# A change to a kernel

A Trainium2 kernel in Tile. Each change is traced through the code before it is run; then its result is given, and at the end why.

## The inputs

From the reference program:

~~~python
D_MODEL = 1024
BATCH = 1
SEQ = 256
DEPTH = 1
MEM_LEN = 256
D_CONV = D_MODEL
CONV_KERNEL = 31
D_SHORT = D_MODEL
SHORT_KERNEL = 3
D_POOL = D_MODEL
POOL_WINDOWS = (2, 4, 8, 16)
N_POOL_GROUPS = 4
POOL_GROUP = D_POOL // N_POOL_GROUPS
N_BRANCHES = 3
D_IN_PROJ = 2 * D_CONV + 3 * D_SHORT + D_POOL + N_BRANCHES * D_MODEL
N_XHEADS = 4
XHEAD_DIM = D_MODEL // N_XHEADS
N_EXPERTS = 32
TOP_K = 4
D_EXPERT = D_MODEL
SWIGLU_LIMIT = 7.0
SWIGLU_ALPHA = 1.702
EXPERT_BLOCK = 128
DEEPNORM_ALPHA = float((2 * DEPTH) ** 0.25)
DEEPNORM_BETA = float((8 * DEPTH) ** -0.25)
LN_EPS = 1e-5
DEPTH_2 = 2
HEAD_DIM = 64
N_SB_HEADS = 8
N_MOBA_HEADS = 8
N_ATT_HEADS = N_SB_HEADS + N_MOBA_HEADS
ATT_W = N_ATT_HEADS * HEAD_DIM
SB_QBLOCK = 128
MOBA_BLOCK = 256
MOBA_TOPK = 3
MOBA_QBLOCK = 32
N_RET_HEADS = 4
RET_DK = D_MODEL // N_RET_HEADS
RET_DV = 2 * RET_DK
RET_QK_W = N_RET_HEADS * RET_DK
RET_V_W = N_RET_HEADS * RET_DV
RET_CHUNK = 128
D_FF = -(-8 * D_MODEL // 768) * 256
def setup_inputs(seed=0):
    out = dict(first_inputs(seed))
    for name, value in second_inputs(seed + 1).items():
        if name != "x":
            out[name + "_2"] = value
    return out
def setup_inputs(seed=0):
    import zlib
    import numpy as np
    out = dict(_drawn_inputs(seed))
    spreads = {}
    factors = {'mem_ln_g': 4.962,
     'mem_ln_b': 2.891,
     'ln_a_b': 4.214,
     'b_a_out': 3.791,
     'b_gu': 8.0,
     'b_down': 8.0,
     'ret_gn_2': 2.883}
    for name, (base, spread) in spreads.items():
        noise = np.random.default_rng([zlib.crc32(name.encode()), seed]).standard_normal(out[name].shape)
        drawn = base * np.exp(spread * noise) if base else spread * noise
        out[name] = __import__('jax').numpy.asarray(drawn.astype(out[name].dtype))
    for name, factor in factors.items():
        out[name] = (out[name] * factor).astype(out[name].dtype)
    return out
~~~

## The kernel

This version passes the check below. Parts that the changes do not touch are left out, as marked.

~~~python
import math
from collections import deque
from contextlib import ExitStack
import numpy as np
import concourse.bass as bass
import concourse.tile as tile
from concourse import mybir
from concourse._compat import with_exitstack
F32 = mybir.dt.float32
F32R = mybir.dt.float32r
I32 = mybir.dt.int32
AF = mybir.ActivationFunctionType
# ... lines 13 to 15 left out
D = 1024
T = 256
NCH = 8
NE = 32
CAP = 64
DFF = 2816
NFF = DFF // 128
# ... lines 23 to 30 left out
HB = 3
# ... lines 32 to 37 left out
AHD = (0, 0, 0, 2)
# ... lines 39 to 70 left out
def _slices(w, cols):
    b = w[:, cols]
    return [b[k * 128:(k + 1) * 128] for k in range(b.shape[0] // 128)]
# ... lines 74 to 79 left out
def _blk(j):
    return slice(j * 256, (j + 1) * 256)
# ... lines 82 to 89 left out
def host_layout(inp):
    A = {k: np.asarray(v) for k, v in inp.items()}
# ... lines 92 to 97 left out
    for n, w in VECS:
# ... lines 99 to 101 left out
        elif n == "conv_b_w":
# ... lines 103 to 109 left out
    def wi(s, j):
        return _slices(win, slice(sec[s] * 1024 + j * 256, sec[s] * 1024 + j * 256 + 256))
# ... lines 112 to 118 left out
    for g in range(4):
        sl += _slices(A["pool_w"][0, g], slice(0, 256))
# ... lines 121 to 129 left out
    r["wpre"], _ = _pack(sl)
# ... lines 131 to 140 left out
    for rows in ((slice(512, 1024), slice(0, 512)) if FIRST else (slice(0, 512), slice(512, 1024))):
# ... lines 142 to 159 left out
    for rows in (slice(0, 1536), slice(1536, 2048)):
# ... lines 161 to 163 left out
    r["wpost"], _ = _pack(sl)
# ... lines 165 to 176 left out
    ci = np.empty((4, 16), np.float32)
    for g, w in enumerate((2, 4, 8, 16)):
        ci[g] = 1.0 / np.minimum(np.arange(16) + 1, w)
    cst.append(np.broadcast_to(ci.reshape(1, 64), (128, 64)))
    r["cst"] = np.ascontiguousarray(np.concatenate(cst, axis=1).astype(np.float32))
    pos = np.arange(T, dtype=np.float32)
    k = np.arange(128)
    q = np.arange(128)
    def tables(dim, rows):
        inv = (np.float32(10000.0) ** (-np.arange(0, dim, 2, dtype=np.float32) / np.float32(dim))).astype(np.float32)
        ang = (pos[:, None] * inv[None, :]).astype(np.float32)
        c, s = np.cos(ang).T, np.sin(ang).T
        rep = rows // c.shape[0]
        return np.tile(c, (rep, 1)), np.tile(s, (rep, 1))
    cm, sm = tables(64, 128)
    cr, sr = tables(256, 128)
    caus = np.where(k[:, None] >= q[None, :], 0.0, NEG)
    strict = (k[:, None] < q[None, :])
    parts = [cm, sm, caus, 0.0 * caus, caus, strict, later]
    r["cst2"] = np.ascontiguousarray(np.concatenate([p.astype(np.float32) for p in parts], axis=1))
    r["cst3"] = np.ascontiguousarray(np.concatenate([cr, sr], axis=1).astype(np.float32))
    parts = []
    for h in range(4):
        lg = np.log1p(-(2.0 ** (-5.0 - h)))
        d = q[None, :] - k[:, None]
        d0 = np.where(d >= 0, np.exp(lg * np.maximum(d, 0)), 0.0)
        d1 = np.exp(lg * (d + 128))
        parts += [d0 / 16.0, d1 / 16.0]
    r["dec"] = np.ascontiguousarray(np.concatenate([p.astype(np.float32) for p in parts], axis=1))
    return {n: np.ascontiguousarray(v) for n, v in r.items()}
INS = ["xT", "memT", "cols", "wpre", "wadb", "cb", "wpost", "rw", "rb", "wgu", "wdn", "bgu", "bdn", "cst", "cst2", "cst3", "cst4", "dec"]
class Weights:
    GR = 4
    def __init__(self, B, dram, share):
        self.B, self.dram, self.share = B, dram, share
        self.i = self.j = 0
        self.ready = deque()
        self.ins = ()
        self.raw = {}
        self.cur = None
        self.place = {}
        self.aside = 0
    def load(self, g, parts=None):
        if parts is None and (g in self.raw or g >= self.dram.shape[0]):
            return
        if g not in self.raw:
            self.raw[g] = self.B.raw.tile([128, 16, 256], F32, tag="raw", name="wraw")
        n = 4 if g == 0 else 1
        for i in parts or range(n):
            w = slice(16 * i // n, 16 * (i + 1) // n)
            self.B.nc.sync.dma_start(self.raw[g][:, w], self.dram[g][:, w])
    def split(self, eng=None):
        g, s = divmod(self.j, 16)
        self.load(g)
        nc = self.B.nc
        src = self.raw[g][:, s:s + self.GR, :]
        if self.aside and self.j // self.GR in self.aside:
            eng = nc.gpsimd
        if self.j in self.place:
            wh, wl = self.place.pop(self.j)
        else:
            wh = self.B.wp.tile([128, self.GR, 256], F32R, tag="wh", name="wh")
            wl = self.B.wp.tile([128, self.GR, 256], F32R, tag="wl", name="wl")
        self.ins = (nc.scalar.activation(wh, src, AF.Copy).ins,
                    (eng or nc.vector).tensor_tensor(wl, src, wh.bitcast(F32), op=ALU.subtract).ins)
        self.ready.append((wh, wl))
        self.j += self.GR
        if s + self.GR == 16:
            del self.raw[g]
    def prefetch(self, n, eng=None):
        while self.j < self.i + n * self.GR:
            self.split(eng)
    def next(self):
        k = self.i % self.GR
        if k == 0:
            if self.i == self.j:
                self.split()
            self.cur = self.ready.popleft()
        self.i += 1
# ... lines 256 to 261 stand in the diff
    B = Block()
    B.nc = nc
    B.tc = tc
    V, S, G, PE = nc.vector, nc.scalar, nc.gpsimd, nc.tensor
    cp = ctx.enter_context(tc.tile_pool(name="cp", bufs=1))
    B.raw = ctx.enter_context(tc.tile_pool(name="raw", bufs=RB))
    tp = ctx.enter_context(tc.tile_pool(name="tp", bufs=TP))
    ps = ctx.enter_context(tc.tile_pool(name="ps", bufs=4, space=PSUM))
    def tmp(shape=(128, 256), tag="t", dt=F32, bufs=None):
        return tp.tile(list(shape), dt, tag=tag, name="tmp_" + tag, bufs=bufs)
    def psum(shape, tag="mm", bufs=None):
        return ps.tile(list(shape), F32, tag=tag, name="ps_" + tag, bufs=bufs)
    X0 = cp.tile([128, NCH, T], F32, name="X0")
    cols = cp.tile([128, NCOL], F32, name="cols")
    cst = cp.tile([128, A["cst"].shape[1]], F32, name="cst")
    ones = cp.tile([128, 128], F32, name="ones")
    mean = cp.tile([128, 128], F32, name="mean")
    eps5 = cp.tile([128, 1], F32, name="eps5")
    eps6 = cp.tile([128, 1], F32, name="eps6")
    G.memset(eps5, 1e-5)
    G.memset(ones, 1.0)
    G.memset(mean, 1.0 / D)
    G.memset(eps6, 1e-6)
    o = 0
    def part(w):
        nonlocal o
        o += w
        return cst[:, o - w:o]
    ident, cinv = part(128), part(64)
    def col(name, c, w=1):
        return cols[:, COL[name] + c:COL[name] + c + w]
    S.activation(tmp((128, 1), tag="junk", bufs=2), eps5, AF.Sigmoid)
    wst = Weights(B, A["wpre"], 0)
    for h in range(2):
        nc.sync.dma_start(X0[:, 4 * h:4 * h + 4], A["xT"][:, 4 * h:4 * h + 4])
        wst.load(0, (range(1), range(1, 4))[h])
    nc.sync.dma_start(cols, A["cols"])
    bg = deque()
    def paced():
        es = ExitStack()
        for i in (*wst.ins, *also):
            es.enter_context(tc.issue_after(i))
        return es
    also = []
    def pump(n):
        if not bg:
            return
        with paced() if pace[0] else ExitStack():
            for _ in range(min(n, len(bg))):
                bg.popleft()()
    pace = [True]
    spare = [lambda: None]
    class Part:
        def __init__(self, st, XH, XL, width):
            self.st, self.XH, self.XL, self.width = st, XH, XL, width
            self.pts = [psum([128, width]) for _ in range(2)]
            self.k = 0
        def run(self, n):
            for k in range(self.k, self.k + n):
                wh, wl = self.st.next()
                for m in range(2):
                    w = slice(m * 128, m * 128 + 128)
                    PE.matmul(self.pts[m], wh[:, w], self.XH[:, k, :self.width], start=(k == 0), stop=False)
# ... lines 325 to 330 stand in the diff
        n = len(kcs)
        with ExitStack() as es:
            for i, kc in enumerate(kcs):
                wh, wl = st.next()
                if i in mid:
                    es.enter_context(tc.issue_after(mid[i]()))
                for m in range(2):
                    w = slice(m * 128, m * 128 + 128)
                    PE.matmul(pts[m], wh[:, w], XH[:, kc, :width], start=(i == 0), stop=False)
                    PE.matmul(pts[m], wh[:, w], XL[:, kc, :width], start=False, stop=False)
                    PE.matmul(pts[m], wl[:, w], XH[:, kc, :width], start=False, stop=(i == n - 1))
                if i % 4 == 3:
                    pump(taps // 2)
        if ahead:
            st.prefetch(ahead)
        def out():
            for m in range(2):
                evac(m, pts[m])
        if rest is None:
            out()
        else:
            rest.append(out)
        pump(taps % 2)
    def product_tok(st, XH, XL, kcs, evac, taps=0):
        spare[0]()
        pts = [psum([128, 256]) for _ in range(2)]
        n = len(kcs)
        for i, kc in enumerate(kcs):
            wh, wl = st.next()
            for t in range(2):
                x = slice(t * 128, t * 128 + 128)
                PE.matmul(pts[t], XH[:, kc, x], wh, start=(i == 0), stop=False)
                PE.matmul(pts[t], XH[:, kc, x], wl, start=False, stop=False)
                PE.matmul(pts[t], XL[:, kc, x], wh, start=False, stop=(i == n - 1))
            if i % 4 == 3:
                pump(taps // 2)
        for t in range(2):
            evac(t, pts[t])
    R8 = list(range(NCH))
    def broad(pool, tag):
        t = pool.tile([128, 2, NCH, T + 4], F32, tag=tag, name="wide")
        return t[:, 0].bitcast(F32R), t[:, 1].bitcast(F32R)
    def columns(H, L, *vs):
        for k, v in enumerate(vs):
            split(H[:, :, T + k], L[:, :, T + k], v)
    def scaled(H, L, c, x, g):
        i = S.activation(H[:, c, :T], x, AF.Copy, scale=g)
        V.scalar_tensor_tensor(L[:, c, :T], x, g, H[:, c, :T].bitcast(F32), op0=ALU.mult, op1=ALU.subtract)
        return i.ins
    def aside(p, n):
        a = tmp((128, 4), tag="aug", bufs=8)
        V.tensor_copy(a[:, :n], p[:, T:T + n])
        return a
    def split(dst_h, dst_l, src):
        return (S.activation(dst_h, src, AF.Copy).ins,
                V.tensor_tensor(dst_l, src, dst_h.bitcast(F32), op=ALU.subtract).ins)
    def behind(*ins):
        es = ExitStack()
        for i in ins:
            es.enter_context(tc.issue_after(i))
        return es
    def spread(dst, v, E):
        for t in range(2):
            d = tmp((128, 128))
            if E is S:
                i = S.activation(d, ident, AF.Copy, scale=v[:, t:t + 1])
            else:
                i = E.tensor_scalar(d, ident, v[:, t:t + 1], None, op0=ALU.mult)
            j = PE.matmul(dst[:, t * 128:t * 128 + 128], ones, d, start=True, stop=True)
        return j.ins
    class Stat:
        def __init__(self, center):
            self.center = center
            self.n = 0
            self.ins = None
            self.t = tp.tile([128, 2, T], F32, tag="stat", name="stat", bufs=2)
            self.late = []
        def add(self, r):
            n = self.n
# ... lines 410 to 415 left out
            elif n == 0:
# ... lines 417 to 426 left out
        def sums(self):
# ... lines 428 to 430 left out
            for i in range(1 + self.center):
                for t in range(2):
                    w = slice(128 * t, 128 * t + 128)
                    xs = [self.t[:, i, w]] + [x[i][:, w] for x in self.late]
                    for n, x in enumerate(xs):
                        i_ = PE.matmul(e[:, i, t:t + 1], x, mean[:, 0:1], start=(n == 0), stop=(n == 2))
            return i_.ins
        def roots(self, eps):
# ... lines 439 to 441 left out
            if self.center:
# ... lines 443 to 450 left out
                S.activation(mu, b, AF.Copy)
# ... lines 452 to 486 left out
    ADA = cp.tile([128, 96], F32, name="ADA")
# ... lines 488 to 491 left out
    def silu_c(pool, after=None):
# ... lines 493 to 498 left out
    def vector_ada(n=1):
        for _ in range(n):
# ... lines 501 to 507 left out
            with paced():
                if i < POOLED[where[0]]:
                    G.tensor_tensor(w[:, i, :], w[:, i, :], cbs[0], op=ALU.mult)
                    S.activation(w[:, i, :], w[:, i, :], AF.Copy, accum_out=ADA[:, k:k + 1])
# ... lines 512 to 518 left out
    rwx = cp.tile([128, NCH, 33], F32, name="rwx")
    rc = cp.tile([128, 2, NE], F32, name="rc")
    gain_ = cp.tile([128, 4, 8], F32, name="gain_")
    sc = cp.tile([128, NCH, 4], F32, name="sc")
    kc = cp.tile([128, 4], F32, name="kc")
    k12 = cp.tile([128, 2, NCH], F32, name="k12")
    mod = ADA.rearrange("p (l s c) -> p l s c", l=2, s=6)
    def gain(n):
        l, i = divmod(n, 2)
        V.scalar_tensor_tensor(gain_[:, n], mod[:, l, 1 + 3 * i], 1.0, col("norm_gains_2", 8 * n, 8), op0=ALU.add, op1=ALU.mult)
    def norm_constants():
# ... lines 530 to 535 left out
        PE.matmul(p, ones, sc, start=True, stop=True)
        V.tensor_reduce(kc, p.rearrange("p c k -> p k c"), axis=AX.X, op=ALU.add)
        V.tensor_scalar(kc[:, 3:4], kc[:, 3:4], 1e-6, None, op0=ALU.add)
# ... lines 539 to 559 left out
    with tc.tile_pool(name="wp", bufs=3, reuse_waits="tile") as wp:
# ... lines 561 to 565 left out
        def single(dt=F32):
            return cp.tile([128, NCH, T], dt, tag="z", name="z")
# ... lines 568 to 570 left out
        XH, XL = pair("A", F32R)
        for h in range(2):
            s = slice(4 * h, 4 * h + 4)
            split(XH[:, s], XL[:, s], X0[:, s])
# ... lines 575 to 577 left out
        def conv_ops(c):
# ... lines 579 to 583 left out
            def other(k):
                w = ap_[:, c, 2 + k:2 + k + T]
                t = tmp(tag="n", bufs=NB)
                S.activation(t, w, AF.Copy, scale=col("conv_a_w", c * 31 + k))
# ... lines 588 to 598 left out
        for j in range(4):
            a1 = []
            product(wst, XH, XL, R8, lambda m, p: a1.append(p), taps=TAPS[0])
# ... lines 602 to 606 left out
            product(wst, XH, XL, R8, glu, taps=TAPS[0])
# ... lines 608 to 610 left out
        pads = cp.tile([128, 3 * 544 + 516], F32, tag="z", name="pads")
# ... lines 612 to 614 left out
        for j in range(4):
            def pool_in(m, p, j=j):
                S.activation(up[:, m, 16:], p, AF.Identity, bias=col("b_in", 40 + 2 * j + m))
            product(wst, XH, XL, R8, pool_in, taps=TAPS[1])
# ... lines 619 to 635 left out
        for j in range(4):
# ... lines 637 to 641 left out
            product(wst, XH, XL, R8, gate_c, taps=TAPS[2])
            us = []
            def v_bc(m, p, j=j):
# ... lines 645 to 648 left out
                S.activation(u, q[:, 0:T], AF.Copy, scale=col("conv_b_w", c * 3))
# ... lines 650 to 652 left out
            product(wst, XH, XL, R8, v_bc, taps=TAPS[2])
# ... lines 654 to 658 left out
            product(wst, XH, XL, R8, gate_b, taps=TAPS[2])
        M = single()
        for g in range(4):
            def pw(m, p, g=g):
                c = 2 * g + m
                S.activation(M[:, c, :], p, AF.Copy, scale=col("pool_scale", c))
            product(wst, PH, PL, [2 * g, 2 * g + 1], pw, taps=TAPS[3])
        for j in range(4):
# ... lines 667 to 671 left out
            product(wst, XH, XL, R8, gcm, taps=TAPS[4])
        MT = B.raw.tile([128, NCH, T], F32, tag="raw", name="MT")
        nc.scalar.dma_start(MT, A["memT"])
        st = Stat(True)
        for c in range(NCH):
            st.add(MT[:, c, :])
        for j in range(4):
# ... lines 679 to 683 left out
            product(wst, XH, XL, R8, gate, taps=TAPS[5])
# ... lines 685 to 689 left out
            product(wst, YH, YL, R8, yb, taps=TAPS[6])
# ... lines 691 to 694 left out
        SG, KT = pair("D")
        for j in range(4):
            def ga(m, p, j=j):
                S.activation(SG[:, 2 * j + m, :], p, AF.Sigmoid, bias=col("b_in", 48 + 2 * j + m))
            product(wst, XH, XL, R8, ga, taps=TAPS[7])
        def keys(j):
            def kk(m, p):
                S.activation(KT[:, 2 * j + m, :], p, AF.Copy)
            product(wst, MH, ML, R8, kk, taps=TAPS[8])
        def vals(j):
            def vv(t, p):
                S.activation(VT[:, j, t, :], p, AF.Copy)
            product_tok(wst, MH, ML, R8, vv, taps=TAPS[8])
# ... lines 708 to 710 left out
        pump(1000)
# ... lines 712 to 716 left out
        spare[0] = early
# ... lines 718 to 726 left out
        for j in range(4):
# ... lines 728 to 734 left out
            product(wst, AH, AL, R8, ya)
# ... lines 736 to 740 left out
        H1 = cp.tile([128, NCH, T + 2], F32R, tag="z", name="H1")
        L1 = pre.tile([128, NCH, T + 2], F32R, tag="A", name="L1")
        columns(H1, L1, col("ln1_g", 0, 8), col("ln1_b", 0, 8))
        QT = SG
        st = Stat(True)
        for j in range(4):
            def ev(m, p, j=j):
                c = 2 * j + m
                V.scalar_tensor_tensor(X1[:, c, :], X0[:, c, :], ALPHA, p, op0=ALU.mult, op1=ALU.add)
                st.add(X1[:, c, :])
                st.ins = scaled(H1, L1, c, X1[:, c, :], col("ln1_g", c))
            product(wst, QH, QL, R8, ev)
        rb1 = tmp(tag="rb", bufs=1)
        st1 = st
        def roots1():
            r = st1.roots(eps5)
            S.activation(rb1, st1.nm[1], AF.Copy)
            return r
        if stop == "x1":
            return debug(X0)
# ... lines 761 to 778 left out
        def turn_probs(h):
# ... lines 780 to 784 left out
            pts = tmp((128, 2, T), tag="pd2", bufs=1)
            V.tensor_copy(pts, pT)
            turned[h] = pts
        def heads_out(h):
            pts = turned.pop(h)
            for m in range(2):
                op = psum([128, T])
                c = 2 * h + m
                for i in range(2):
                    PE.matmul(op, VT[:, h, i, m * 128:m * 128 + 128], pts[:, i, :], start=(i == 0), stop=(i == 1))
                S.activation(OH[:, c, :], op, AF.Copy)
# ... lines 796 to 809 left out
        for j in range(4):
# ... lines 811 to 816 left out
            product(wst, H1, L1, R8, qq, taps=6, width=T + 2, mid=mids.get(j, {}), rest=held if j == 0 else None)
            for c in range(3 * j - 3, min(NCH, 3 * j)):
                if c >= 0:
                    bg.append(lambda c=c: normal(X1, X0, None, None, c, (st1.nm[0], rb1), col("ln1_g", c), col("ln1_b", c)))
            for i, f in enumerate(steps):
                if 0 <= j - i:
                    bg.append(lambda f=f, h=j - i: f(h))
        pump(1000)
# ... lines 825 to 830 left out
        lp = [psum([128, 33], tag="st", bufs=2) for _ in range(2)]
        ssq = tp.tile([128, T], F32, tag="sq", name="ssq", bufs=2)
        for j in range(4):
            def ev(m, p, j=j):
                c = 2 * j + m
                V.scalar_tensor_tensor(X0[:, c, :], X0[:, c, :], ALPHA, p, op0=ALU.mult, op1=ALU.add)
                if c == 0:
                    S.activation(ssq, X0[:, c, :], AF.Square)
                elif c < 6:
                    q = tmp()
                    S.activation(q, X0[:, c, :], AF.Square)
                    G.tensor_tensor(ssq, ssq, q, op=ALU.add)
            product(wst, OH, OL, R8, ev, taps=6)
            if j == 0:
                pump(1000)
            if j == 3:
                late_sq = tmp((128, 2, T), tag="pd2", bufs=1)
                for m in range(2):
                    S.activation(late_sq[:, m], X0[:, 6 + m, :], AF.Square)
            for m in range(2):
                c = 2 * j + m
                for t in range(2):
                    w = slice(t * 128, t * 128 + 128)
                    PE.matmul(lp[t], X0[:, c, w], rwx[:, c], start=(c == 0), stop=(c == 7))
            if j == 3:
                es = psum([128, 2], tag="tp", bufs=2)
                for t in range(2):
                    w = slice(t * 128, t * 128 + 128)
                    PE.matmul(es[:, t:t + 1], ssq[:, w], mean[:, 0:1], start=True, stop=False)
                    for m in range(2):
                        es_ins = PE.matmul(es[:, t:t + 1], late_sq[:, m, w], mean[:, 0:1], start=False, stop=(m == 1)).ins
            with tc.issue_after(es_ins) if j == 3 else ExitStack():
                p = psum([128, 2, 2, 128], tag="tp", bufs=2)
                for m in range(2):
                    for t in range(2):
                        PE.transpose(p[:, t, m], X0[:, 2 * j + m, t * 128:t * 128 + 128], ident)
                S.activation(x2t[:, :, 256 * j:256 * j + 256], p.rearrange("p t m n -> p t (m n)"), AF.Copy)
        nmu, sd = tmp((128, 2), tag="nmu", bufs=1), tmp((128, 2), tag="rsd", bufs=1)
        m2 = tmp((128, 2), tag="mx")
        for t in range(2):
            V.tensor_scalar(nmu[:, t:t + 1], lp[t][:, NE:], -1.0, None, op0=ALU.mult)
        V.tensor_tensor(m2, nmu, nmu, op=ALU.mult)
        V.tensor_tensor(m2, es, m2, op=ALU.subtract)
        S.activation(sd, m2, AF.Sqrt, bias=eps5)
        V.reciprocal(sd, sd)
        L = cp.tile([128, 2, NE], F32, name="L")
        for t in range(2):
            V.scalar_tensor_tensor(L[:, t], rc[:, 0], nmu[:, t:t + 1], lp[t][:, :NE], op0=ALU.mult, op1=ALU.add)
        for t in range(2):
            V.scalar_tensor_tensor(L[:, t], L[:, t], sd[:, t:t + 1], rc[:, 1], op0=ALU.mult, op1=ALU.add)
        nb = tmp((128, 2), tag="sm")
        V.tensor_tensor(nb, nmu, sd, op=ALU.mult)
        S.activation(x2t[:, 0], x2t[:, 0], AF.Identity, scale=sd[:, 0:1], bias=nb[:, 0:1])
        G.tensor_scalar(x2t[:, 1], x2t[:, 1], nmu[:, 1:2], sd[:, 1:2], op0=ALU.add, op1=ALU.mult)
    sums = {}
    def stats(c):
        if c == 0:
            p = psum([128, 2, 5], tag="st", bufs=2)
            sums["a"] = [p[:, t, 0:3] for t in range(2)]
            sums["q"] = [p[:, t, 3:5] for t in range(2)]
            sums["all"] = p
            zero = tmp((128, 10), tag="zero", bufs=1)
            G.memset(zero, 0.0)
            PE.matmul(p.rearrange("p t k -> p (t k)"), ones, zero, start=True, stop=False)
            sums["u"] = broad(B.raw, "raw")
            columns(*sums["u"], k12[:, 0], k12[:, 1], mod[:, 0, 0], mod[:, 0, 0])
        q = tmp()
        if c in QP:
            G.tensor_tensor(q, X0[:, c, :], X0[:, c, :], op=ALU.mult)
        else:
            sums["ins"] = S.activation(q, X0[:, c, :], AF.Square).ins
        scaled(*sums["u"], c, X0[:, c, :], k12[:, 0, c:c + 1])
        for k, x, w in (("a", X0[:, c, :], 3), ("q", q, 2)):
            for t in range(2):
                PE.matmul(sums[k][t], x[:, t * 128:t * 128 + 128], sc[:, c, :w], start=False, stop=(c == 7 and k == "q" and t == 1))
    lead = []
    def begin(n):
        if not lead:
            w = B.raw.tile([128, 2, 8, 256], F32, tag="raw", name="wfirst").bitcast(F32R)
            post_w.place.update({4 * g: (w[:, 0, 4 * g:4 * g + 4], w[:, 1, 4 * g:4 * g + 4]) for g in range(2)})
            post_w.prefetch(2)
            lead.append(Part(post_w, *sums["u"], T + 4))
        lead[0].run(n)
    post_w = Weights(B, A["wpost"], 0)
    spare[0] = lambda: None
    while vec[0]:
        vector_ada()
    with tc.tile_pool(name="moe", bufs=1, reuse_waits="tile") as mo:
        experts(tc, A, B, pre, mo, tmp, psum, X0, (ident, tri, iota, ones, mean), Stat, normal, col, eps5, L, x2t, nmu, sd, bgu, es_ins, stats, spread, norm_constants, begin)
    mid.close()
    if stop == "x3":
        return debug(X0)
    wst = post_w
    wst.aside = ASIDE
    with tc.tile_pool(name="wp2", bufs=3, reuse_waits="tile") as wp, tc.tile_pool(name="post", bufs=1, reuse_waits="tile") as post:
# ... lines 926 to 935 stand in the diff
                    if into:
                        fix(p, into(m))
                    else:
                        evac(m, fix(p))
                k = len(first)
                if lead:
                    pts = lead.pop().pts
                    held.append(lambda: [out(m, pts[m]) for m in range(2)])
                    return
                product(wst, *U, R8, out, taps=taps if k > (UB - 2 if w == 2 else UB3 - 3) else max(taps, UTAP if w == 2 else UT), width=T + w, mid=mid, rest=held if k == UB - 1 and w == 2 else None)
                if chains and k == UB3 - CH:
                    chains.popleft()()
                if not first:
# ... lines 949 to 954 stand in the diff
        held = []
        def modulated(st, n):
            l, i = divmod(n, 2)
            columns(*st.U, mod[:, l, 3 * i], mod[:, l, 3 * i])
            rb = tmp(tag="rb", bufs=1)
            def roots():
                r = st.roots(eps6)
                S.activation(rb, st.nm[1], AF.Copy)
                return r
            def fix(p, y=None):
                a = aside(p, 1)
                t = tmp()
                y = tmp() if y is None else y
                i = V.tensor_tensor(t, p[:, :T], rb, op=ALU.mult).ins
                also[:] = [i, S.activation(y, t, AF.Identity, bias=a[:, 0:1]).ins]
                return y
            def chain():
                for c in range(NCH):
                    bg.append(lambda c=c: normal(X0, None, HH, HL, c, (None, rb), gain_[:, n, c:c + 1], mod[:, l, 3 * i, c:c + 1]))
            def roots_then():
                r = roots()
                held.pop()()
                chain()
                also.clear()
                return r
            for k in range(UB):
                first.append((st.U, 2, fix, {0: {6: st.sums}, 1: {2: roots_then}}.get(k, {})))
        def gated_add(n, XH, XL, kcs, part=False, taps=0):
            l, i = divmod(n, 2)
            st = Stat(False) if not part else None
            U = None
            if n < 3 and not part:
                U = st.U = broad(B.raw, "raw")
                gain(n + 1)
# ... lines 989 to 1000 stand in the diff
            V.tensor_tensor(a, pts[0], cos, op=ALU.mult)
            V.tensor_tensor(b, pts[1], sin, op=ALU.mult)
            G.tensor_tensor(dst[:, 0, :], a, b, op=ALU.subtract)
            V.tensor_tensor(d, pts[1], cos, op=ALU.mult)
            V.tensor_tensor(e, pts[0], sin, op=ALU.mult)
            G.tensor_tensor(dst[:, 1, :], d, e, op=ALU.add)
# ... lines 1007 to 1027 stand in the diff
        s5 = tmp((128, 5, 2), tag="s5", bufs=1)
        V.tensor_copy(s5, sums["all"].rearrange("p t k -> p k t"))
        s1, s4, s6, s2, s3 = (s5[:, k] for k in range(5))
        r4 = tmp((128, 4, 2), tag="r4", bufs=1)
        nmu3, rs3, rm3, rr3 = (r4[:, k] for k in range(4))
        u = [tmp((128, 2), tag="u", bufs=8) for _ in range(6)]
        V.tensor_scalar(nmu3, s1, -1.0, None, op0=ALU.mult)
        V.tensor_tensor(u[0], s1, s1, op=ALU.mult)
        V.tensor_tensor(u[1], s2, u[0], op=ALU.subtract)
        S.activation(u[1], u[1], AF.Sqrt, bias=eps5)
        V.tensor_tensor(u[2], s4, nmu3, op=ALU.mult)
        V.scalar_tensor_tensor(u[2], u[2], 2.0, s3, op0=ALU.mult, op1=ALU.add)
        V.scalar_tensor_tensor(u[2], u[0], kc[:, 1:2], u[2], op0=ALU.mult, op1=ALU.add)
        V.scalar_tensor_tensor(u[3], nmu3, kc[:, 2:3], s6, op0=ALU.mult, op1=ALU.add)
        V.reciprocal(rs3, u[1])
        V.tensor_tensor(u[2], u[2], rs3, op=ALU.mult)
        V.scalar_tensor_tensor(u[2], u[3], 2.0, u[2], op0=ALU.mult, op1=ALU.add)
        V.tensor_tensor(u[4], u[2], rs3, op=ALU.mult)
        root = S.activation(u[4], u[4], AF.Sqrt, bias=kc[:, 3:4]).ins
        V.reciprocal(rm3, u[4])
        V.tensor_tensor(rr3, rm3, rs3, op=ALU.mult)
        nmb = tmp(tag="mu", bufs=1)
        nmc, rrc, rmc, rsc = (psum([128, T], tag=t, bufs=2) for t in ("tp", "st", "st", "tp"))
        rsb = tmp(tag="sq", bufs=2)
        def scale3():
            spread(nmc, nmu3, S)
            S.activation(nmb, nmc, AF.Copy)
            spread(rrc, rr3, V)
            i = spread(rmc, rm3, S)
            i = spread(rsc, rs3, G)
            S.activation(rsb, rsc, AF.Copy)
            return i
        def fix3(p, y=None):
            a = aside(p, 3)
            t = tmp()
            y = tmp() if y is None else y
            V.scalar_tensor_tensor(t, nmb, a[:, 0:1], p[:, :T], op0=ALU.mult, op1=ALU.add)
            if F3:
                i = V.tensor_tensor(t, t, rrc, op=ALU.mult).ins
                w = tmp()
                j = S.activation(w, rmc, AF.Identity, scale=a[:, 1:2], bias=a[:, 2:3]).ins
                G.tensor_tensor(y, t, w, op=ALU.add)
                also[:] = [i, j]
                return y
            V.tensor_tensor(t, t, rrc, op=ALU.mult)
            i = V.scalar_tensor_tensor(t, rmc, a[:, 1:2], t, op0=ALU.mult, op1=ALU.add).ins
            also[:] = [i, S.activation(y, t, AF.Identity, bias=a[:, 2:3]).ins]
            return y
        def chain3():
            def h0(c):
                a = X0[:, c, :]
                E = G if c in GA else V
                E.tensor_tensor(a, a, nmb, op=ALU.add)
                w, v = (tmp(tag="n", bufs=NB) for _ in range(2))
                S.activation(w, rmc, AF.Identity, scale=k12[:, 1, c:c + 1], bias=mod[:, 0, 0, c:c + 1])
                V.scalar_tensor_tensor(v, a, k12[:, 0, c:c + 1], rrc, op0=ALU.mult, op1=ALU.mult)
                E = G if c in GB else V
                E.tensor_tensor(v, v, w, op=ALU.add)
                split(HH[:, c, :], HL[:, c, :], v)
            def back(c):
                x = X0[:, c, :]
                if BK:
                    G.tensor_tensor(x, x, rsb, op=ALU.mult)
                    S.activation(x, x, AF.Identity, scale=col("ln3_g", c), bias=col("ln3_b", c))
                else:
                    V.scalar_tensor_tensor(x, x, col("ln3_g", c), rsb, op0=ALU.mult, op1=ALU.mult)
                    G.tensor_scalar(x, x, col("ln3_b", c), None, op0=ALU.add)
            for c in range(NCH):
                bg.append(lambda c=c: h0(c))
            backs.extend(lambda c=c: back(c) for c in range(NCH))
        backs = []
        def now():
            i = scale3()
            held.pop()()
            return i
        chains.append(chain3)
        for k in range(UB3):
            first.append((sums["u"], 4, fix3, {1: {K3: now}}.get(k, {})))
        due = deque(int(x) for x in DUE)
        def later():
            vector_ada(due.popleft() if due else 1)
        spare[0] = later
        where[0] = 1
        if FIRST:
            silu_c(post, root)
        else:
            with tc.issue_after(silu_c(post, root)):
                S.preload_act_table_set("natural_log_exp_and_others")
        with tc.tile_pool(name="att", bufs=1, reuse_waits="tile") as at:
            c2 = at.tile([128, A["cst2"].shape[1]], F32, name="cst2")
# ... lines 1118 to 1120 left out
            OH = at.tile([128, NCH, T], F32R, name="OH")
            OL = at.tile([128, NCH, T], F32R, name="OL")
            def wide(tag="e", bufs=4):
                return at.tile([128, 384], F32, tag=tag, bufs=bufs, name=tag)
            def values(c, aT, VT, base):
# ... lines 1126 to 1132 left out
                S.activation(OH[:, c, :], p, AF.Copy)
# ... lines 1134 to 1138 left out
            for half in (1, 0):
                qkv[half] = [at.tile([128, 4, T], F32, tag=n, bufs=2, name=n) for n in ("KT", "QT")] + [at.tile([128, 2, 512], F32, tag="VT", bufs=2, name="VT")]
            def project(n, half, taps):
                KT, QT, VT = qkv[half]
                if n != "v":
                    dst = {"k": KT, "q": QT}[n]
                    for j in range(2):
                        into = None
                        if half == 0:
                            def ev(m, p, dst=dst, j=j):
                                S.activation(dst[:, 2 * j + m, :], p, AF.Copy, scale=0.125 if dst is QT else 1.0)
                            if dst is KT:
                                def into(m, j=j):
                                    return KT[:, 2 * j + m, :]
                        else:
                            got = []
                            def ev(m, p, dst=dst, j=j, got=got):
# ... lines 1156 to 1158 left out
                        project_h(ev, taps=taps, into=into)
                    return
                for j in range(2):
                    def vv(t, p, j=j):
                        S.activation(VT[:, t, 256 * j:256 * j + 256], p, AF.Copy)
                    product_tok(wst, HH, HL, R8, vv, taps=taps)
            state, aT = {}, {}
            last_exp = [None]
            def sb_scores(h):
                c, x = divmod(h, 2)
                KT, QT, _ = qkv[0]
                row = slice(64 * x, 64 * x + 64)
# ... lines 1171 to 1193 left out
            def mb_scores(h):
                g, r = divmod(h, 4)
                KT, QT, _ = qkv[1]
                row = slice(32 * r, 32 * r + 32)
# ... lines 1198 to 1205 left out
                for q in range(2):
                    w = slice(128 * q, 128 + 256 * q)
                    V.tensor_tensor_reduce(s[:, w], sp_[:, w], caus3[:, w], 0.125, 8.0 * NEG, op0=ALU.add, op1=ALU.max, accum_out=mx[:, q:q + 1])
                V.tensor_scalar(mx, mx, -1.0, None, op0=ALU.mult)
                for q in range(2):
                    w = slice(128 * q, 128 + 256 * q)
                    last_exp[0] = S.activation(s[:, w], s[:, w], AF.Exp, bias=mx[:, q:q + 1], accum_out=sm[:, q:q + 1])
                V.reciprocal(sm, sm)
                for q in range(2):
                    w = slice(128 * q, 128 + 256 * q)
# ... lines 1216 to 1237 left out
            for i, (n, half) in enumerate(QKV):
                if i == HB:
                    schedule(*heads[FIRST], FIRST)
                project(n, half, PJ[i])
            pump(1000)
# ... lines 1243 to 1246 left out
            pump(PP)
            gated_add(0, OH, OL, list(range(4 * FIRST, 4 * FIRST + 4)), part=True, taps=PT)
            pump(1000)
# ... lines 1250 to 1252 left out
        if stop == "y0":
            return debug(X0)
        st = ffn(st, 1)
        if stop == "f0":
            return debug(X0)
        modulated(st, 2)
        with tc.tile_pool(name="ret", bufs=1, reuse_waits="tile") as rt:
# ... lines 1260 to 1307 left out
            for h in range(4):
# ... lines 1309 to 1312 left out
                for j in range(2):
                    def gg(m, p, j=j):
                        S.activation(sg[:, 2 * j + m, :], p, AF.Silu)
                    project_h(gg, taps=4)
                pump(1000)
                for dst in (QR, KR):
                    got = []
                    def ev(m, p, dst=dst, got=got):
# ... lines 1321 to 1323 left out
                    project_h(ev)
                for j in range(2):
                    def vv(t, p, j=j):
                        S.activation(vt[:, t, 256 * j:256 * j + 256], p, AF.Copy)
                    product_tok(wst, HH, HL, R8, vv)
                retain(h, QR, KR, vt, sg)
            gated_add(2, OH, OL, list(range(12)), part=True, taps=2)
            pump(1000)
            st = gated_add(2, OH, OL, list(range(12, 16)))
        if stop == "y1":
            return debug(X0)
        st = ffn(st, 3)
        nm = st.finish(eps6)
        for c in range(NCH):
            y = tmp()
            V.scalar_tensor_tensor(y, X0[:, c, :], col("final_norm_2", c), nm[1], op0=ALU.mult, op1=ALU.mult)
            nc.sync.dma_start(out[:, c, :], y)
def experts(tc, A, B, pre, mo, tmp, psum, X0, consts, Stat, normal, col, eps5, L, x2t, nmu, sd, bgu, es_ins, stats, spread, norm_constants, begin):
    nc = tc.nc
    V, S, G, PE = nc.vector, nc.scalar, nc.gpsimd, nc.tensor
    ident, tri, iota, ones, mean = consts
    def small(shape, name, dt=F32):
        return mo.tile(list(shape), dt, name=name)
# ... lines 1347 to 1350 left out
    def raw(shape, name):
        if turn_raw[0] == KH:
            turn_raw[0] += 1
            turn_raw[1] = 1
            return head.tile(shape, F32, name=name)
        tag = PAT[(turn_raw[0] - turn_raw[1]) % len(PAT)]
        turn_raw[0] += 1
        if tag:
            return pre.tile(shape, F32, tag=tag, name=name)
        return B.raw.tile(shape, F32, tag="raw", name=name)
    def load(i):
# ... lines 1362 to 1364 left out
        e = slice(2 * i, 2 * i + 2)
# ... lines 1366 to 1380 left out
    row = [slice(64 * x, 64 * x + 64) for x in range(2)]
# ... lines 1382 to 1392 left out
    gt = small([128, 2, NE], "gt")
# ... lines 1394 to 1402 left out
    V.tensor_tensor(eq, L, fourth, op=ALU.is_equal)
    V.tensor_tensor(gt, L, fourth, op=ALU.is_gt)
# ... lines 1405 to 1407 left out
    V.tensor_reduce(cnt, gt, axis=AX.X, op=ALU.add)
# ... lines 1409 to 1414 left out
    V.tensor_tensor(mask, mask, gt, op=ALU.add)
# ... lines 1416 to 1429 left out
        V.tensor_tensor(ex, ex, mask, op=ALU.mult)
    V.tensor_reduce(sm, ex, axis=AX.X, op=ALU.add)
# ... lines 1432 to 1434 left out
    def gather(i, then=None):
        e = slice(2 * i, 2 * i + 2)
        St, GS = (tmp((128, 2, 2, CAP)) for _ in range(2))
# ... lines 1438 to 1468 left out
    acc = X0
    def residual():
# ... lines 1471 to 1474 left out
        S.activation(mu, b[:, 0], AF.Copy)
        for c in range(NCH):
            normal(X0, X0, None, None, c, (mu, b[:, 1]), col("ln2_g", c), col("ln2_b", c))
    def biases(bdn):
# ... lines 1479 to 1483 left out
        for c in range(NCH):
            p = psum([128, T], tag="tp", bufs=2)
            PE.matmul(p, bdn[:, c * 128:c * 128 + 128], gT, start=True, stop=True)
            V.scalar_tensor_tensor(acc[:, c, :], X0[:, c, :], ALPHA, p, op0=ALU.mult, op1=ALU.add)
# ... lines 1488 to 1511 left out
    def overflow(work):
        with tc.For_i(0, NE, 1) as e:
# ... lines 1514 to 1520 left out
            at = work.tile([128, D], F32, tag="actT", name="ato")
            actT = at.rearrange("p (k s) -> p k s", k=NCH)
# ... lines 1523 to 1526 left out
            for r in range(2):
# ... lines 1528 to 1543 left out
                banks = [psum([128, 512]) for _ in range(4)]
# ... lines 1545 to 1552 left out
                yb = [psum([128, 512], tag="st", bufs=2) for _ in range(2)]
# ... lines 1554 to 1562 left out
    for i in range(NE // 2):
# ... lines 1564 to 1568 left out
        if i == 0:
            once.close()
            work = es.enter_context(tc.tile_pool(name="work", bufs=1, reuse_waits="tile"))
# ... lines 1572 to 1598 left out
        yb = [psum([128, 512], tag="st", bufs=2) for _ in range(2)]
        Y = work.tile([128, D], F32, tag="Y", name="Y")
        last_pair = i == NE // 2 - 1
        for j in range(2):
# ... lines 1603 to 1610 left out
            S.activation(Y[:, 512 * j:512 * j + 256], yb[j][:, :256], AF.Copy)
# ... lines 1612 to 1620 left out
def kernel(**inputs):
# ... lines 1622 to 1625 left out
    aps = {n: nc.dram_tensor(f"in_{n}", arrays[n].shape, F32, kind="ExternalInput").ap() for n in INS}
# ... lines 1627 to 1632 left out
~~~

## The check

Each version is built for the chip and then run in the instruction-level simulator with its race detector on. The run must end, and the outputs must be finite and agree with the reference within bounds. A version can fail by a data race, a semaphore race, a deadlock, NaN or inf, wrong values, a read of memory that it has not written, or a refusal by the build. The simulator fills memory that was never written with NaN and refuses most reads of bytes that still belong to an earlier tile. Tile gives a tile its slot at its first write; tiles of one tag take their slots in the order in which the code first writes them, while other ready work may be reordered; a deadlock over slots is found when the kernel is built. The race detector takes semaphore waits and drains, with what follows from them, as order. Queue order serves between TensorE's matmuls and transposes, except in the row-tile case below; on another engine it does not order a compute instruction's write after an earlier compute instruction's read, whatever the distance. It also counts as data races, when nothing orders them, two engines on one PSUM bank and 32-partition quadrant, reads included; two matmuls from different row tiles of one tiling mode into one bank and quadrant; and two Pool instructions in which different Q7 cores both read or both write the same 16 partitions, the cores being counted from each operand's start partition. A wait on an engine's compute instruction covers its earlier compute instructions. Most reads of SBUF or PSUM bytes last written under another tensor's name are refused, padding included.

## Change 1, to the kernel above

~~~diff
--- before.py
+++ after.py
@@ -256,6 +256,12 @@
         return self.cur[0][:, k, :], self.cur[1][:, k, :]
 class Block:
     pass
+class Chunks:
+    def __init__(self, tiles, part):
+        self.tiles, self.part = tiles, part
+    def __getitem__(self, at):
+        c = at[-2]
+        return self.tiles[c // 4][:, self.part, c % 4, at[-1]]
 @with_exitstack
 def program(ctx: ExitStack, tc: tile.TileContext, A, out, stop=None):
     nc = tc.nc
@@ -325,6 +331,34 @@
                     PE.matmul(self.pts[m], wh[:, w], self.XL[:, k, :self.width], start=False, stop=False)
                     PE.matmul(self.pts[m], wl[:, w], self.XH[:, k, :self.width], start=False, stop=(k == NCH - 1))
             self.k += n
+    def parts(t):
+        h, l = t[:, 0], t[:, 1]
+        joint[id(h)] = h, t
+        return h, l
+    joint = {}
+    def product2(st, XH, kcs, evac, taps=0, ahead=0):
+        spare[0]()
+        both = joint[id(XH)][1]
+        pts = [psum([128, 2, T]) for _ in range(2)]
+        n = len(kcs)
+        for i, kc in enumerate(kcs):
+            wh, wl = st.next()
+            for m in range(2):
+                w = slice(m * 128, m * 128 + 128)
+                PE.matmul(pts[m], wh[:, w], both[:, :, kc, :], start=(i == 0), stop=False)
+                PE.matmul(pts[m][:, 0], wl[:, w], XH[:, kc, :], start=False, stop=(i == n - 1))
+            if i % 4 == 3:
+                pump(taps // 2)
+        if ahead:
+            st.prefetch(ahead)
+        for m in range(2):
+            evac(m, pts[m])
+        pump(taps % 2)
+    def folded(p):
+        t, y = tmp(), tmp()
+        S.activation(t, p[:, 1], AF.Copy)
+        V.tensor_tensor(y, p[:, 0], t, op=ALU.add)
+        return y
     def product(st, XH, XL, kcs, evac, taps=0, width=T, mid={}, rest=None, ahead=0):
         spare[0]()
         pts = [psum([128, width]) for _ in range(2)]
@@ -926,10 +960,11 @@
         B.wp = wp
         nones = post.tile([128, 128], F32, name="nones")
         G.memset(nones, -1.0)
-        HH = cp.tile([128, NCH, T], F32R, tag="z", name="HH")
-        HL = post.tile([128, NCH, T], F32R, name="HL")
+        hs = [cp.tile([128, 2, 4, T], F32R, tag="z", name="H0"), post.tile([128, 2, 4, T], F32R, name="H1")]
+        HH, HL, HJ = Chunks(hs, 0), Chunks(hs, 1), Chunks(hs, slice(None))
+        joint[id(HH)] = HH, HJ
         first = deque()
-        def project_h(evac, taps=0, into=None):
+        def project_h(evac, taps=0, into=None, evac2=None):
             if first:
                 U, w, fix, mid = first.popleft()
                 def out(m, p):
@@ -949,6 +984,8 @@
                     pump(1000)
                     bg.extend(backs)
                     backs.clear()
+            elif evac2:
+                product2(wst, HH, R8, evac2, taps=taps)
             else:
                 product(wst, HH, HL, R8, evac, taps=taps)
         chains = deque()
@@ -989,12 +1026,16 @@
             for j in range(4):
                 def ev(m, p, j=j):
                     c = 2 * j + m
-                    V.scalar_tensor_tensor(X0[:, c, :], p, mod[:, l, 2 + 3 * i, c:c + 1], X0[:, c, :], op0=ALU.mult, op1=ALU.add)
+                    for p in (p[:, 0], p[:, 1]) if len(p.shape) == 3 else (p,):
+                        V.scalar_tensor_tensor(X0[:, c, :], p, mod[:, l, 2 + 3 * i, c:c + 1], X0[:, c, :], op0=ALU.mult, op1=ALU.add)
                     if not part:
                         st.add(X0[:, c, :])
                     if U:
                         st.ins = scaled(*U, c, X0[:, c, :], gain_[:, n + 1, c:c + 1])
-                product(wst, XH, XL, kcs, ev, taps=taps, ahead=AHD[j] if U else 0)
+                if len(kcs) == NFF:
+                    product2(wst, XH, kcs, ev, taps=taps, ahead=AHD[j] if U else 0)
+                else:
+                    product(wst, XH, XL, kcs, ev, taps=taps, ahead=AHD[j] if U else 0)
             return st
         def rotary(pts, cos, sin, dst):
             a, b, d, e = (tmp() for _ in range(4))
@@ -1007,21 +1048,20 @@
         def ffn(st, n):
             modulated(st, n)
             with tc.tile_pool(name="ffn", bufs=1, reuse_waits="tile") as fp:
-                FH = fp.tile([128, NFF, T], F32R, name="FH")
-                FL = fp.tile([128, NFF, T], F32R, name="FL")
+                FH, FL = parts(fp.tile([128, 2, NFF, T], F32R, name="F"))
                 for j in range(NFF // 2):
                     sgs = []
                     def gt(m, p):
                         sg = tmp()
                         S.activation(sg, p, AF.Silu)
                         sgs.append(sg)
-                    project_h(gt)
+                    project_h(gt, evac2=lambda m, p: gt(m, folded(p)))
                     def upp(m, p, j=j):
                         c = 2 * j + m
                         x = tmp()
                         V.tensor_tensor(x, p, sgs[m], op=ALU.mult)
                         split(FH[:, c, :], FL[:, c, :], x)
-                    project_h(upp)
+                    project_h(upp, evac2=lambda m, p: upp(m, folded(p)))
                 return gated_add(n, FH, FL, list(range(NFF)))
         with behind(sums["ins"]):
             table = S.activation(tmp((128, 1), tag="junk", bufs=2), eps5, AF.Sqrt).ins
~~~

### Trace

**Step 1. The hunks in order.**
- `Chunks`: a Python index wrapper over two tiles. It touches no memory.
- `parts`, `joint`, `product2`, `folded`: PSUM tag "mm" tiles become `[128, 2, T]`. One matmul covers `wh` times both halves, and one covers `wl` times the high half. `folded` takes two "t" tiles.
- `HH`/`HL`: formerly one "z" tile and one `post` tile. Now they are two `[128, 2, 4, T]` tiles, each holding four chunks of both parts.
- `project_h`: new `evac2` branch, taken only once `first` is empty.
- `gated_add`: `ev` accepts a 3-D `p`, and `product2` is used when `len(kcs) == NFF`.
- `ffn`: `FH`/`FL` become one tile F, and `evac2` lambdas are added.

**Step 2. Does `Chunks` give the right bytes?**
`HH[:, 5, :]` has `at[-2] = 5`, so it yields `tiles[1][:, 0, 1, :]`, shape [128, 256]. `HL` gives part 1 of the same tile. `HJ[:, :, 5, :]` yields `tiles[1][:, slice(None), 1, :]`, shape [128, 2, 256]. At c = 0 it is `tiles[0]` chunk 0, and at c = 7 it is `tiles[1]` chunk 3.
`product` reads `XH[:, kc, :width]` and `product_tok` reads `XH[:, kc, x]`; both have three indices. `split(HH[:, c, :], HL[:, c, :], v)` does too. The body of `normal`, which also receives `HH, HL`, is left out. A two-index form there would break, but nothing printed shows one.

**Step 3. Does `joint` find its partner?**
`joint[id(HH)] = HH, HJ`, and `joint[id(XH)][1]` is `HJ`. For the FFN, `parts` makes `h = t[:, 0]` once, stores `(h, t)` and returns that same object as `FH`. `gated_add(n, FH, FL, ...)` passes it on unchanged as `XH`. The dictionary keeps the first FFN's `h` alive, so the second FFN cannot receive the same id. `both[:, :, kc, :]` on F is [128, 2, 256] with an outer step of 22·256 elements along the free dimension, so partitions still come from dim 0.

**Step 4. Accumulation in `product2`, with n = 22.**
One tile is 2·256·4 = 2048 bytes, exactly one bank. The moving operand and the output are 512 columns, the limit the Trainium skill's TensorE and PSUM pages give.
- i = 0, m = 0: `start=True` clears the bank's bits and writes all 512 columns. The `wl` matmul then adds on `pts[m][:, 0]`, whose bits are set.
- i = 10: both matmuls add.
- i = 21: both add again, and the second carries the stop.

Could a second `start` in the same bank wipe a partial sum? There is only one per bank, because m = 1 uses another tile. Column half 0 ends as wh·H + wl·H, and half 1 as wh·L. Their sum equals the three former terms.

**Step 5. Half 1 never gets `stop=True`. Does that matter?**
The PSUM page measures `last_mm` as having no observable effect and allows a synchronised read inside a group. The reads in `folded` and `ev` touch bytes written by the matmuls of the last i, and Tile orders them after those. The kernel also reads `sums["all"]`, where stop is set only on the `q`, t = 1 columns. That closes the question.

**Step 6. Can ScalarE and VectorE meet in one bank in `folded`?**
`S.activation(t, p[:, 1], AF.Copy)` reads half 1, and `V.tensor_tensor(y, p[:, 0], t, ...)` reads half 0 of the same bank. VectorE needs `t`, so it waits for the ScalarE instruction to complete. Each instruction has at most one PSUM tensor input. For m = 1 the bank is a different tile. A later product's `start` matmul into the slot waits for the tile's release, which depends on both readers.

**Step 7. Does tag "t" run out of slots?**
The new steady order of first writes is t, y, sg0, t, y, sg1 for the gate, then t, y, x for m = 0 of `upp`. `sgs[0]` must live until x is written, so seven tiles are spanned from sg0 to x. The value of `TP` is left out.
At the start of each FFN the old code already runs `fix` for the first gate and up products: `t = tmp()`, `y = tmp()`, then `sg = tmp()`, with t, y, x following in `upp`. The first gate is held and released by `roots_then` in the second product, so that pair makes the same sequence, with any tiles of `chain` on top. The new order holds no tile across a longer span, so no slot cycle arises from it.

**Step 8. `ev` in `gated_add`.**
A 3-D `p` gives two updates X0 = p·gate + X0, the second reading the first's result. This is a same-engine read after write, which the VectorE page says needs a semaphore. Tile tracks the dependency through `X0[:, c, :]` and emits the wait. The gate applies to each half, and gate·(p0 + p1) is intended. `st.add` and `scaled` come after the loop, so they see the finished value. Calls with 4 or 12 chunks keep `product` and 2-D tiles. `ahead` is still passed, and `spare[0]()` runs once per product as before.

**Step 9. Closures in `ffn`.**
`lambda m, p: gt(m, folded(p))` runs inside the same iteration, so `gt` and `sgs` are current. With `first` non-empty the plain `evac` is used on `fix(p)` or `p`, and `evac2` is unused. `upp` binds j by default. `x = p * sgs[m]` now has two SBUF inputs, both starting at partition 0, so the differing-quadrant hazard does not arise.

**Step 10. Space and slot of "z".**
H0 is 2·4·256·4 = 8192 bytes, the old `HH` size; `pads` in that tag is (3·544 + 516)·4 = 8592. The `post` tile is 8192 as before. F is 2·22·256·4 = 45056 bytes, equal to `FH` plus `FL`. H0 takes the "z" slot at the first chunk's write, after the earlier "z" tile's readers, as `HH` did. The name "H1" recurs in another pool. Names such as "KT" already recur for separate tiles, so this is no new kind of use.

**Step 11. Are all H bytes written before `product2` reads them?**
The chain puts eight `normal` calls in `bg`, each filling chunk c's high and low parts. The `product2` branch needs `first` empty. The popping path ends with `if not first:`, whose following lines are partly left out, with `pump(1000)` shown after it. The old `product` read the same chunks of both parts at the same points, so the joint read of chunk kc needs no write that its two predecessors lacked. In the next modulation, rewrites of H0 and H1 are ordered behind these reads by Tile.

**Step 12. Weighing.**
No fault has been found in the printed lines. The riskiest new access is the pair of reads of one bank in `folded`; `V.tensor_tensor(y, p[:, 0], t, op=ALU.add)` closes it by depending on `t`. The remaining doubt is how the unseen `normal` indexes `HH`, and the unseen value of `TP`. The forecast is that the version passes.

Verdict before the run: it passes the check (chance of passing: 88 in 100).

### Result

The version passed the check. It also gave the right result on a Trainium2 chip.

## Why change 1 passed

A near version read memory that it had not written, or went out of bounds:

~~~text
RuntimeError: Attempt to read data for sbuf tensor OH_9922 (id: 1206) accessed memory that's potentially conflicting with
  - wdn_9533 (line 1399, id: 1165)
~~~

From that version to this one:

~~~diff
--- before.py
+++ after.py
@@ -962,6 +962,6 @@
         G.memset(nones, -1.0)
         hs = [cp.tile([128, 2, 4, T], F32R, tag="z", name="H0"), post.tile([128, 2, 4, T], F32R, name="H1")]
-        HH, HL, HB = Chunks(hs, 0), Chunks(hs, 1), Chunks(hs, slice(None))
-        joint[id(HH)] = HH, HB
+        HH, HL, HJ = Chunks(hs, 0), Chunks(hs, 1), Chunks(hs, slice(None))
+        joint[id(HH)] = HH, HJ
         first = deque()
         def project_h(evac, taps=0, into=None, evac2=None):
~~~

The easiest thing to break was a name, not a matmul. The module sets `HB = 3`, and inside `program` the attention loop tests `if i == HB:` before `schedule(*heads[FIRST], FIRST)`. The near version assigned `HB` locally to `Chunks(hs, slice(None))`, so the nested test compared an integer with an object and was never true. That `schedule` call was skipped without a build error. `OH` and `OL` then lacked the chunks of that half when `gated_add(0, OH, OL, list(range(4 * FIRST, 4 * FIRST + 4)), part=True, taps=PT)` read them, likely the refused read. The message fits: a read of `OH` met bytes still belonging to `wdn`. The only difference between the versions is the new name, `HH, HL, HJ = ...` with `joint[id(HH)] = HH, HJ`, which leaves `HB` at 3. The rule comes from Python scoping in the code; the message shows its effect.

The rest holds too. Each `product2` bank gets one `start` over all 512 columns, and `pts[m][:, 0]` then adds onto set bits. In `folded`, VectorE takes `t` as an operand and so waits for ScalarE's read of the same bank.

The trace in hindsight. The forecast was right, but two side remarks are false. Step 9 says that with `first` non-empty `evac` is used on `fix(p)` or `p`; `out` only ever calls `evac(m, fix(p))`, or `fix(p, into(m))` without `evac`. Step 11 says that lines after `if not first:` are partly left out; the diff shows them in full, `pump(1000)` coming first, so the queued chain is emitted before any `product2` that reads `HH`. Neither remark changes the verdict. Steps 3, 4 and 6 carried it: the partner lookup, one `start` per full bank, and the dependency through `t`. The recounts hold: 2·256·4 = 2048, (3·544 + 516)·4 = 8592, 2·22·256·4 = 45056. The trace did not test whether names newly assigned in `program` hide a module constant, which is the fault of the near version. Step 7 rested on the unprinted `TP`, and step 2 on the unprinted body of `normal`; the pass settles both for this version, in that the build found no slot deadlock and the indexing worked.

To carry over. When a change assigns a new local name in a large kernel function with nested helpers, search that function for reads of the same name as a module constant. A hidden constant can silently skip the call that writes a buffer.
